# A change to a kernel

A Trainium2 kernel in Tile. Each change is traced through the code before it is run; then its result is given, and at the end why.

## The inputs

From the reference program:

~~~python
D_MODEL = 1024
BATCH = 1
SEQ = 512
DEPTH = 1
N_MEM = 256
XATTN_HEADS = 4
XATTN_HEAD_DIM = D_MODEL // XATTN_HEADS
D_FF = 2816
GLA_HEADS = 4
GLA_DK = 64
GLA_DV = 128
GLA_KEY_W = GLA_HEADS * GLA_DK
GLA_VAL_W = GLA_HEADS * GLA_DV
GATE_RANK = 16
GATE_TAU = 16.0
CHUNK = 64
CONV_W = 512
CONV_K = 3
D_MIX = GLA_VAL_W + CONV_W
EPS = 1e-6
IN_SPLITS = (GLA_KEY_W, GLA_KEY_W, GLA_VAL_W, GLA_VAL_W, GATE_RANK, GATE_RANK,
             CONV_W, CONV_W, CONV_W)
D_IN = sum(IN_SPLITS)
kernel_name = "hybrid_gla_shortconv_macaron_memxattn"
_drawn_inputs = setup_inputs
def setup_inputs(seed: int = 0) -> dict:
    key = jax.random.key(seed)
    ks = iter(jax.random.split(key, 40))
    def dense(shape, fan_in):
        return jax.random.normal(next(ks), shape, jnp.float32) * (fan_in ** -0.5)
    def gain(shape):
        return 1.0 + 0.02 * jax.random.normal(next(ks), shape, jnp.float32)
    def small(shape, scale=0.02, offset=0.0):
        return offset + scale * jax.random.normal(next(ks), shape, jnp.float32)
    L = DEPTH
    return {
        "x": jax.random.normal(next(ks), (BATCH, SEQ, D_MODEL), jnp.float32),
        "mem": jax.random.normal(next(ks), (BATCH, N_MEM, D_MODEL), jnp.float32),
        "ffn1_norm": gain((L, D_MODEL)),
        "ffn1_w_gate": dense((L, D_MODEL, D_FF), D_MODEL),
        "ffn1_w_up": dense((L, D_MODEL, D_FF), D_MODEL),
        "ffn1_w_down": dense((L, D_FF, D_MODEL), D_FF),
        "mix_norm": gain((L, D_MODEL)),
        "w_in": dense((L, D_MODEL, D_IN), D_MODEL),
        "gate_fwd_w": dense((L, GATE_RANK, GLA_KEY_W), GATE_RANK),
        "gate_fwd_b": small((L, GLA_KEY_W), 0.5, 1.0),
        "gate_bwd_w": dense((L, GATE_RANK, GLA_KEY_W), GATE_RANK),
        "gate_bwd_b": small((L, GLA_KEY_W), 0.5, 1.0),
        "gla_norm": gain((L, GLA_VAL_W)),
        "conv_w": dense((L, CONV_K, CONV_W), CONV_K),
        "conv_b": small((L, CONV_W)),
        "w_out": dense((L, D_MIX, D_MODEL), D_MIX),
        "xattn_norm": gain((L, D_MODEL)),
        "mem_norm": gain((L, D_MODEL)),
        "xattn_w_q": dense((L, D_MODEL, D_MODEL), D_MODEL),
        "xattn_w_kv": dense((L, D_MODEL, 2 * D_MODEL), D_MODEL),
        "xattn_w_o": dense((L, D_MODEL, D_MODEL), D_MODEL),
        "ffn2_norm": gain((L, D_MODEL)),
        "ffn2_w_gate": dense((L, D_MODEL, D_FF), D_MODEL),
        "ffn2_w_up": dense((L, D_MODEL, D_FF), D_MODEL),
        "ffn2_w_down": dense((L, D_FF, D_MODEL), D_FF),
        "final_norm": gain((D_MODEL,)),
    }
def setup_inputs(seed=0):
    import zlib
    import numpy as np
    out = dict(_drawn_inputs(seed))
    spreads = {}
    factors = {'ffn1_norm': 4.826,
     'gate_bwd_w': 2.696,
     'gla_norm': 8.0,
     'conv_b': 5.562,
     'xattn_norm': 8.0,
     'mem_norm': 8.0,
     'ffn2_norm': 8.0,
     'final_norm': 2.805}
    for name, (base, spread) in spreads.items():
        noise = np.random.default_rng([zlib.crc32(name.encode()), seed]).standard_normal(out[name].shape)
        drawn = base * np.exp(spread * noise) if base else spread * noise
        out[name] = __import__('jax').numpy.asarray(drawn.astype(out[name].dtype))
    for name, factor in factors.items():
        out[name] = (out[name] * factor).astype(out[name].dtype)
    return out
~~~

## The kernel

This version passes the check below.

~~~python
from contextlib import ExitStack
import concourse.bass as bass
import concourse.tile as tile
from concourse import mybir
from concourse.masks import make_identity
from concourse._compat import with_exitstack
F32 = mybir.dt.float32
F32R = mybir.dt.float32r
I32 = mybir.dt.int32
AF = mybir.ActivationFunctionType
ALU = mybir.AluOpType
AX = mybir.AxisListType
P = 128
T = 512
D = 1024
KD = D // P
DFF = 2816
KF = DFF // P
NM = 256
EPS = 1e-6
H = 4
NCH = 8
WARM = 10
AHEAD = 150
@with_exitstack
def layer_kernel(ctx: ExitStack, tc: tile.TileContext, t: dict, outT: bass.AP):
    nc = tc.nc
    const = ctx.enter_context(tc.tile_pool(name="const", bufs=1))
    resid = ctx.enter_context(tc.tile_pool(name="resid", bufs=1))
    wpool = ctx.enter_context(tc.tile_pool(name="wpool", bufs=2))
    act = ctx.enter_context(tc.tile_pool(name="act", bufs=1))
    tmp = ctx.enter_context(tc.tile_pool(name="tmp", bufs=2))
    small = ctx.enter_context(tc.tile_pool(name="small", bufs=2))
    psum = ctx.enter_context(tc.tile_pool(name="psum", bufs=8, space=bass.MemoryType.PSUM))
    def after(later, earlier):
        tc.add_manual_dep(later.ins, earlier.ins.name,
                          mybir.DependencyInfo(mybir.DependencyClass.NoSync, mybir.DependencyReason.DATA),
                          reason="order of the activation tables")
    def bank(name):
        return psum.tile([P, T], F32, tag="bank", name=name)
    def big(name, dt=F32):
        return act.tile([P, T], dt, tag="big", name=name, bufs=44)
    def unit(src, n, name):
        raw = wpool.tile([P, n], F32, tag="raw", name=f"raw_{name}", bufs=4)
        hi = wpool.tile([P, n], F32R, tag="whi", name=f"whi_{name}", bufs=3)
        lo = wpool.tile([P, n], F32R, tag="wlo", name=f"wlo_{name}", bufs=3)
        if src is not None:
            with tc.high_priority(AHEAD):
                nc.sync.dma_start(raw, src)
                wsplit(raw, hi, lo, slice(0, n))
            return hi, lo
        return raw, hi, lo
    def wsplit(raw, hi, lo, c):
        nc.scalar.activation(hi[:, c], raw[:, c], AF.Copy)
        nc.vector.tensor_tensor(lo[:, c], raw[:, c], hi[:, c].bitcast(F32), ALU.subtract)
    def mm3(ps, whi, wlo, xhi, xlo, start, stop):
        nc.tensor.matmul(ps, lhsT=whi, rhs=xhi, start=start, stop=False)
        nc.tensor.matmul(ps, lhsT=whi, rhs=xlo, start=False, stop=False)
        nc.tensor.matmul(ps, lhsT=wlo, rhs=xhi, start=False, stop=stop)
        tick()
    pend = []
    def tick():
        if pend:
            pend.pop(0)()
    def flush():
        while pend:
            pend.pop(0)()
    def mm_cols(ps, w, x, ks, first=True, last=True, tok=slice(0, T)):
        whi, wlo = w
        for n, (kw, kx) in enumerate(ks):
            c = slice(kw * P, (kw + 1) * P)
            mm3(ps, whi[:, c], wlo[:, c], x[kx][0][:, tok], x[kx][1][:, tok],
                first and n == 0, last and n == len(ks) - 1)
    ALL = [(k, k) for k in range(KD)]
    ones = const.tile([P, P], F32, name="ones")
    nc.gpsimd.memset(ones, 1.0)
    mhalf = const.tile([P, 4], F32, name="mhalf")
    nc.gpsimd.memset(mhalf, -0.5)
    first_table = small.tile([P, 4], F32, tag="warm", name="first_table", bufs=1)
    nc.scalar.activation(first_table, mhalf, AF.Silu)
    wps = bank("warm")
    for i in range(WARM):
        nc.tensor.matmul(wps[:, 0:P], lhsT=ones, rhs=ones, start=(i == 0), stop=(i == WARM - 1))
    onesr = const.tile([P, P], F32R, name="onesr")
    nc.scalar.activation(onesr, ones, AF.Copy)
    ident = const.tile([P, P], F32, name="ident")
    make_identity(nc, ident)
    gains = const.tile([P, 6, KD], F32, name="gains")
    headc = const.tile([P, 2 * H], F32, name="headc")
    convc = const.tile([P, 4, 4], F32, name="convc")
    G1, GMIX, GXA, GMEM, G2, GFIN = range(6)
    x = [resid.tile([P, T], F32, name=f"x{d}") for d in range(KD)]
    xs = [(resid.tile([P, T], F32R, name=f"xh{d}"), resid.tile([P, T], F32R, name=f"xl{d}"))
          for d in range(KD)]
    def split(src, hi, lo):
        nc.scalar.activation(hi, src, AF.Copy)
        nc.vector.tensor_tensor(lo, src, hi.bitcast(F32), ALU.subtract)
    def scaled_split(src, g, hi, lo):
        nc.scalar.activation(hi, src, AF.Copy, scale=g)
        nc.vector.scalar_tensor_tensor(lo, src, g, hi.bitcast(F32), ALU.mult, ALU.subtract)
    def rstd_tok(sq, n, width, name):
        ps = bank(f"rt_{name}")
        r = small.tile([P, n], F32, tag="rt", name=f"r_{name}", bufs=3)
        def one(i, m):
            nc.tensor.matmul(ps[:, i:i + 1], lhsT=sq[m][:, i * P:(i + 1) * P], rhs=ones[:, 0:1],
                             start=(i == 0 and m == 0), stop=(i == n - 1 and m == len(sq) - 1), skip_group_check=True)
        def rest():
            ms = small.tile([P, n], F32, tag="ms", name=f"ms_{name}")
            nc.vector.tensor_scalar(ms, ps[:, 0:n], 1.0 / width, EPS, ALU.mult, ALU.add)
            nc.gpsimd.tensor_tensor(r, ms, mhalf[:, 0:n], ALU.pow)
        todo = [[lambda i=i, m=m: one(i, m) for i in range(n)] for m in range(len(sq))]
        todo[-1].append(rest)
        return r, todo
    def spread(r, n, name, parts=2):
        flush()
        if parts == 1:
            ps = bank(f"sp_{name}")[:, 0:n * P]
            dg = tmp.tile([P, T], F32, tag="sq", name=f"dg_{name}", bufs=2)[:, 0:n * P]
            nc.vector.tensor_tensor(dg.rearrange("p (i c) -> p i c", c=P), ident.unsqueeze(1).broadcast_to([P, n, P]),
                                    r.unsqueeze(2).broadcast_to([P, n, P]), ALU.mult)
            nc.tensor.matmul(ps, lhsT=ones, rhs=dg, start=True, stop=True)
            return ps
        ps = bank(f"sp_{name}")[:, 0:n * P]
        rh = small.tile([P, n], F32R, tag="rh", name=f"rh_{name}")
        rl = small.tile([P, n], F32R, tag="rl", name=f"rl_{name}")
        nc.vector.tensor_copy(rh, r)
        nc.vector.tensor_tensor(rl, r, rh.bitcast(F32), ALU.subtract)
        for m, part in enumerate((rh, rl)):
            dg = tmp.tile([P, T], F32R, tag="sq", name=f"dg_{name}{m}", bufs=2)[:, 0:n * P]
            nc.vector.tensor_tensor(dg.rearrange("p (i c) -> p i c", c=P), ident.unsqueeze(1).broadcast_to([P, n, P]),
                                    part.bitcast(F32).unsqueeze(2).broadcast_to([P, n, P]), ALU.mult)
            nc.tensor.matmul(ps, lhsT=onesr, rhs=dg, start=(m == 0), stop=(m == 1))
        return ps
    class Norm:
        def __init__(self, gi, name):
            self.gi, self.name = gi, name
            self.ssq = tmp.tile([P, T], F32, tag="ssq", name=f"ssq_{name}", bufs=1)
        def scale(self, d):
            if self.gi != GFIN:
                scaled_split(x[d], gains[:, self.gi, d:d + 1], xs[d][0], xs[d][1])
        def square(self, d):
            if d == 0:
                nc.scalar.activation(self.ssq, x[d], AF.Square)
            else:
                sq = tmp.tile([P, T], F32, tag="sq", name=f"sq_{self.name}{d}", bufs=2)
                nc.scalar.activation(sq, x[d], AF.Square)
                nc.gpsimd.tensor_tensor(self.ssq, self.ssq, sq, ALU.add)
        def add(self, d):
            self.scale(d)
            self.square(d)
        def tok(self):
            self.r, todo = rstd_tok([self.ssq], 4, D, self.name)
            pend.extend(todo[0])
            return self.r
        def rows(self):
            ps = spread(self.r, 4, self.name)
            rstd = tmp.tile([P, T], F32, tag="rstd", name=f"rstd_{self.name}", bufs=1)
            nc.scalar.copy(rstd, ps)
            return rstd
    DOWN = ((0, 8), (8, 15), (15, KF))
    def first_units(wgu, norm):
        g, u = unit(None, D, "ga0"), unit(None, D, "ua0")
        for k in range(0, KD, 2):
            c = slice(k * P, (k + 2) * P)
            for d in (k, k + 1):
                nc.sync.dma_start(x[d], t["xT"][d * P:(d + 1) * P, :])
                if d == k:
                    nc.sync.dma_start(g[0][:, c], wgu[0, 0][:, c])
                else:
                    nc.sync.dma_start(u[0][:, c], wgu[0, 1][:, c])
        for k in range(0, KD, 2):
            c = slice(k * P, (k + 2) * P)
            norm.scale(k)
            wsplit(*g, c)
            wsplit(*u, c)
            norm.scale(k + 1)
        return g[1:], u[1:]
    def ffn(wgu, wd, norm, nxt, name, first=None):
        hs = []
        rstd = None
        def finish(f, pg, pu):
            a = tmp.tile([P, T], F32, tag="fa", name=f"fa_{name}{f}")
            nc.vector.tensor_tensor(a, pg, rstd, ALU.mult)
            s = tmp.tile([P, T], F32, tag="fs", name=f"fs_{name}{f}")
            nc.scalar.activation(s, a, AF.Silu)
            b = tmp.tile([P, T], F32, tag="fb", name=f"fb_{name}{f}")
            nc.vector.tensor_tensor(b, pu, rstd, ALU.mult)
            h = tmp.tile([P, T], F32, tag="fh", name=f"fh_{name}{f}")
            nc.gpsimd.tensor_tensor(h, s, b, ALU.mult)
            hh, hl = big(f"hh_{name}{f}", F32R), big(f"hl_{name}{f}", F32R)
            split(h, hh, hl)
            hs.append((hh, hl))
        waiting = []
        wait = 1 if first is None else 2
        for f in range(KF):
            pg, pu = bank(f"pg_{name}{f}"), bank(f"pu_{name}{f}")
            if f == 0 and first is not None:
                g, u = first
                for k in range(KD):
                    mm_cols(pg, g, xs, [(k, k)], k == 0, k == KD - 1)
                    mm_cols(pu, u, xs, [(k, k)], k == 0, k == KD - 1)
                for d in range(KD):
                    norm.square(d)
            else:
                if f == wait:
                    norm.tok()
                mm_cols(pg, unit(wgu[f, 0], D, f"g{name}{f}"), xs, ALL)
                flush()
                mm_cols(pu, unit(wgu[f, 1], D, f"u{name}{f}"), xs, ALL)
                if f == wait:
                    rstd = norm.rows()
            waiting.append((f, pg, pu))
            if rstd is not None:
                for w in waiting:
                    finish(*w)
                waiting = []
        for d in range(KD):
            us = [unit(wd[d, :, k0 * P:k1 * P], (k1 - k0) * P, f"d{name}{d}{k0}") for k0, k1 in DOWN]
            if nxt is None and d == KD - 1:
                finale(us, hs)
                return
            ps = bank(f"pd_{name}{d}")
            for u, (k0, k1) in zip(us, DOWN):
                mm_cols(ps, u, hs, [(k - k0, k) for k in range(k0, k1)], k0 == 0, k1 == KF)
            nc.vector.scalar_tensor_tensor(x[d], ps, 0.5, x[d], ALU.mult, ALU.add)
            (nxt or nf).add(d)
    def finale(us, hs):
        last = KD - 1
        half = T // 2
        toks = [slice(i * half, (i + 1) * half) for i in range(2)]
        sq = [tmp.tile([P, T], F32, tag="sq", name=f"sq_f{i}", bufs=2)[:, 0:half] for i in range(2)]
        parts = [rstd_tok([nf.ssq[:, tok], sq[i]], half // P, D, f"f{i}") for i, tok in enumerate(toks)]
        for i, tok in enumerate(toks):
            y = [tmp.tile([P, T], F32, tag=("fa", "fb", "fs", "fh")[d], name=f"y{d}_{i}") for d in range(KD // 2)]
            def gain(d, tok=tok, y=y):
                nc.scalar.activation(y[d // 2][:, (d % 2) * half:(d % 2 + 1) * half], x[d][:, tok], AF.Copy,
                                     scale=gains[:, GFIN, d:d + 1])
            def out(i=i, tok=tok, y=y):
                ps = spread(parts[i][0], half // P, f"f{i}", 1)
                for d in range(KD // 2):
                    nc.vector.tensor_tensor(y[d].rearrange("p (e c) -> p e c", c=half),
                                            y[d].rearrange("p (e c) -> p e c", c=half),
                                            ps.unsqueeze(1).broadcast_to([P, 2, half]), ALU.mult)
                    nc.sync.dma_start(outT[2 * d * P:2 * (d + 1) * P, tok].rearrange("(e p) c -> p e c", p=P),
                                      y[d].rearrange("p (e c) -> p e c", c=half))
            for d in range(last):
                gain(d)
            ps = bank(f"pd_f{i}")[:, 0:half]
            if i == 0:
                pend.extend([lambda: None] * 10 + parts[0][1][0] + parts[1][1][0])
            for u, (k0, k1) in zip(us, DOWN):
                mm_cols(ps, u, hs, [(k - k0, k) for k in range(k0, k1)], k0 == 0, k1 == KF, tok)
            nc.vector.scalar_tensor_tensor(x[last][:, tok], ps, 0.5, x[last][:, tok], ALU.mult, ALU.add)
            nc.vector.tensor_tensor(sq[i], x[last][:, tok], x[last][:, tok], ALU.mult)
            gain(last)
            if i == 0:
                pend.extend([lambda: None] * 3 + parts[0][1][1] + [lambda: None] * 7 + [out])
            else:
                flush()
                for f in parts[1][1][1]:
                    f()
                out()
    nc.scalar.dma_start(gains, t["gains"])
    n1 = Norm(G1, "n1")
    first = first_units(t["w1gu"], n1)
    nmix = Norm(GMIX, "nmix")
    ffn(t["w1gu"], t["w1d"], n1, nmix, "a", first)
    win = t["win"]
    NP = H // 2
    DIRS = range(2)
    nc.sync.dma_start(headc, t["headc"])
    nc.sync.dma_start(convc, t["convc"])
    gbias = const.tile([P, 2 * NP], F32, name="gbias")
    for r in DIRS:
        for hh in range(2):
            nc.sync.dma_start(gbias[hh * 64:(hh + 1) * 64, r * NP:(r + 1) * NP],
                              t["headc"][r * 64:(r + 1) * 64, hh:H:2])
    gatew = big("gatew")[0:32, :]
    for r in DIRS:
        nc.sync.dma_start(gatew[:, r * NP * P:(r + 1) * NP * P].rearrange("p (h c) -> p h c", c=64),
                          t["gatew"].rearrange("p (h r c) -> p r h c", r=2, c=64)[:, r])
    gh, gl = big("gh", F32R)[0:32, :], big("gl", F32R)[0:32, :]
    split(gatew, gh, gl)
    mraw = [big(f"mraw{i}") for i in range(KD // 2)]
    for i in range(KD // 2):
        nc.sync.dma_start(mraw[i], t["memT"][i])
    mf = const.tile([P, P], F32, name="mf")
    mb = const.tile([P, P], F32, name="mb")
    nc.gpsimd.memset(mf, 1.0)
    nc.gpsimd.memset(mb, 1.0)
    nc.gpsimd.affine_select(mf, mf, pattern=[[1, P]], compare_op=ALU.is_ge, fill=0.0, base=0, channel_multiplier=-1)
    nc.gpsimd.affine_select(mb, mb, pattern=[[-1, P]], compare_op=ALU.is_ge, fill=0.0, base=0, channel_multiplier=1)
    nc.gpsimd.memset(mf[0:64, 64:128], 0.0)
    nc.gpsimd.memset(mb[64:128, 0:64], 0.0)
    rst = [big(f"rst{r}") for r in DIRS]
    for r, first_of in enumerate((0, 63)):
        nc.gpsimd.memset(rst[r], 1.0)
        nc.gpsimd.memset(rst[r][:, first_of:T:64], 0.0)
    VK = {0: (256, 4), 1: (288, 3)}
    vps = {}
    def vz(part, at=None, then=None):
        width, per = VK[part]
        for i in range(4):
            if part == 0:
                if i % 2 == 0:
                    vb = bank(f"vps0{i}")
                vps[0, i] = vb[:, (i % 2) * width:(i % 2 + 1) * width]
            else:
                vps[1, i] = bank(f"vps1{i}")[:, 0:width]
        for j, src in enumerate(win[f"v{part}"]):
            n = min(per, KD - j * per)
            whi, wlo = unit(src[:, 0:n * width], n * width, f"wv{part}{j}")
            for kk in range(n):
                k = j * per + kk
                if k == at:
                    then()
                c = slice(kk * width, (kk + 1) * width)
                for i in range(4):
                    tk = slice(i * P, (i + 1) * P)
                    st = k == 0 and (part == 1 or i % 2 == 0)
                    for m, (xv, wv) in enumerate(((0, whi), (0, wlo), (1, whi))):
                        nc.tensor.matmul(vps[part, i], lhsT=xs[k][xv][:, tk], rhs=wv[:, c], start=st and m == 0,
                                         stop=(k == KD - 1 and m == 2), skip_group_check=True)
                    tick()
    vz(1, 4, nmix.tok)
    rtok = nmix.r
    v = [big(f"v{i}") for i in range(4)]
    zn = small.tile([P, 4, 32], F32, tag="zn", name="zn", bufs=1)
    flush()
    for i in range(4):
        nc.vector.tensor_scalar_mul(zn[:, i, :], vps[1, i][:, 256:288], rtok[:, i:i + 1])
    rstd = nmix.rows()
    for i in range(4):
        nc.vector.tensor_scalar_mul(v[i][:, 256:512], vps[1, i][:, 0:256], rtok[:, i:i + 1])
    q2 = [big(f"q2_{j}") for j in range(NP)]
    k2 = [big(f"k2_{j}") for j in range(NP)]
    def qk(dst, key, j, sc, between=None):
        ps = bank(f"{key}ps{j}")
        w = unit(win[key][j], D, f"w{key}{j}")
        mm_cols(ps, w, xs, ALL[:4], True, False)
        if between:
            between()
        mm_cols(ps, w, xs, ALL[4:], False, True)
        nc.vector.scalar_tensor_tensor(dst[j], ps, sc, rstd, ALU.mult, ALU.mult)
    zh = tmp.tile([32, T], F32R, tag="fa", name="zh")
    zl = tmp.tile([32, T], F32R, tag="fa", name="zl")
    def turn_z():
        zps = bank("zps")
        for i in range(4):
            nc.tensor.transpose(zps[0:32, i * P:(i + 1) * P], zn[:, i, :], ident)
        nc.scalar.copy(zh, zps[0:32, :])
        nc.vector.tensor_tensor(zl, zps[0:32, :], zh.bitcast(F32), ALU.subtract)
    GT = [(r, j) for j in range(NP) for r in DIRS]
    lgs, ts, lns = {}, {}, []
    def gates():
        for r, j in GT:
            ps = bank(f"gps{r}{j}")
            n = r * NP + j
            c = slice(n * P, (n + 1) * P)
            mm3(ps, gh[:, c], gl[:, c], zh, zl, True, True)
            ta = big(f"ta{r}{j}")
            nc.scalar.activation(ta, ps, AF.Abs, bias=gbias[:, n:n + 1])
            mn = big(f"mn{r}{j}")
            nc.vector.tensor_scalar(mn, ps, gbias[:, n:n + 1], 0.0, ALU.add, ALU.min)
            lgs[r, j] = mn
            ts[r, j] = ta
        exps = [nc.scalar.activation(ts[g], ts[g], AF.Exp, scale=-1.0) for g in GT]
        lns.extend(nc.scalar.activation(ts[g], ts[g], AF.Ln, bias=1.0) for g in GT)
        for ln in lns:
            for e in exps:
                after(ln, e)
        for g in GT:
            nc.vector.tensor_tensor(lgs[g], lgs[g], ts[g], ALU.subtract)
    qk(q2, "q", 0, 0.125, turn_z)
    qk(q2, "q", 1, 0.125, gates)
    qin, kin, kst, dec = {}, {}, {}, {}
    def gate(r, j):
        bc, lg = ts[r, j], lgs[r, j]
        if r == 0:
            nc.vector.tensor_tensor_scan(bc, rst[0], lg, 0.0, ALU.mult, ALU.add)
        else:
            nc.vector.tensor_tensor_scan(bc[:, ::-1], rst[1][:, ::-1], lg[:, ::-1], 0.0, ALU.mult, ALU.add)
        last_of = 63 if r == 0 else 0
        blh = small.tile([P, NCH], F32, tag="bl", name=f"bl{r}{j}", bufs=4)
        nc.vector.tensor_copy(blh, bc[:, last_of:T:64])
        nc.vector.tensor_tensor(lg.rearrange("p (n c) -> p n c", c=64), blh.unsqueeze(2).broadcast_to([P, NCH, 64]),
                                bc.rearrange("p (n c) -> p n c", c=64), ALU.subtract)
        dh = small.tile([P, NCH], F32, tag="dec", name=f"dec{r}{j}", bufs=4)
        e1 = big(f"e1{r}{j}")
        e = nc.scalar.activation(e1, bc, AF.Exp, scale=1.0 / 16.0)
        for ln in lns:
            after(e, ln)
        nc.scalar.activation(lg, lg, AF.Exp, scale=1.0 / 16.0)
        nc.scalar.activation(bc, bc, AF.Exp, scale=-1.0 / 16.0)
        nc.scalar.activation(dh, blh, AF.Exp, scale=1.0 / 16.0)
        dec[r, j] = dh
        nc.vector.tensor_tensor(lg, k2[j], lg, ALU.mult)
        kst[r, j] = lg
        nc.gpsimd.tensor_tensor(bc, k2[j], bc, ALU.mult)
        kin[r, j] = bc
        nc.gpsimd.tensor_tensor(e1, q2[j], e1, ALU.mult)
        qin[r, j] = e1
    qk(k2, "k", 0, 1.0)
    qk(k2, "k", 1, 1.0)
    gate(0, 0)
    vz(0)
    for i in range(4):
        nc.vector.tensor_scalar_mul(v[i][:, 0:256], vps[0, i], rtok[:, i:i + 1])
    gate(1, 0)
    ROWS = [slice(0, 64), slice(64, 128)]
    sr = []
    mixed = [None] * KD
    def gla(j):
        Ss = {}
        def S(r, rows, n):
            return Ss[r][n // 4][rows, (n % 4) * P:(n % 4 + 1) * P]
        for r in DIRS:
            tp = bank(f"tp{r}{j}")
            for i in range(4):
                nc.tensor.transpose(tp[:, i * P:(i + 1) * P], kst[r, j][:, i * P:(i + 1) * P], ident)
            kn = big(f"kn{r}{j}")
            nc.scalar.copy(kn, tp)
            Ss[r] = [big(f"S{r}{j}{i}") for i in range(2)]
            order = list(range(NCH)) if r == 0 else list(range(NCH))[::-1]
            nc.gpsimd.memset(S(r, slice(0, P), order[0]), 0.0)
            yield
            dS = [bank(f"dS{r}{j}{i}") for i in range(2)]
            for n in order:
                tk = ROWS[n % 2]
                for hh in range(2):
                    h = 2 * j + hh
                    nc.tensor.matmul(dS[n % 2][ROWS[hh], (n // 2) * P:(n // 2 + 1) * P],
                                     lhsT=kn[tk, (n // 2) * P + hh * 64:(n // 2) * P + (hh + 1) * 64],
                                     rhs=v[n // 2][tk, h * P:(h + 1) * P],
                                     start=n in order[:2], stop=n in order[-2:], skip_group_check=True)
            def ds(n):
                return dS[n % 2][:, (n // 2) * P:(n // 2 + 1) * P]
            full = slice(0, P)
            nc.vector.tensor_copy(S(r, full, order[1]), ds(order[0]))
            for a, b in zip(order[1:], order[2:]):
                nc.vector.scalar_tensor_tensor(S(r, full, b), S(r, full, a), dec[r, j][:, a:a + 1], ds(a),
                                               ALU.mult, ALU.add)
            yield
        aps = [[bank(f"ap{j}{hh}{r}") for r in DIRS] for hh in range(2)]
        for i in range(4):
            c = slice(i * P, (i + 1) * P)
            for r in DIRS:
                for hh in range(2):
                    nc.tensor.matmul(aps[hh][r][:, c], lhsT=kin[r, j][ROWS[hh], c], rhs=qin[r, j][ROWS[hh], c],
                                     start=(i == 0), stop=(i == 3), skip_group_check=True)
        atts = []
        for hh in range(2):
            att = big(f"att{j}{hh}")
            nc.gpsimd.memset(att, 0.0)
            def put(mask, src):
                nc.vector.copy_predicated(att.rearrange("p (i c) -> p i c", c=P),
                                          mask.bitcast(I32).unsqueeze(1).broadcast_to([P, 4, P]),
                                          src.rearrange("p (i c) -> p i c", c=P))
            put(mb, aps[hh][1])
            both = big(f"both{j}{hh}")
            nc.vector.tensor_tensor(both, aps[hh][0], att, ALU.add)
            put(mf, both)
            atts.append(att)
        yield
        ops = [bank(f"ops{j}{hh}") for hh in range(2)]
        for hh in range(2):
            h = 2 * j + hh
            for i in range(4):
                c = slice(i * P, (i + 1) * P)
                nc.tensor.matmul(ops[hh][:, c], lhsT=v[i][:, h * P:(h + 1) * P], rhs=atts[hh][:, c],
                                 start=(i == 0), stop=False, skip_group_check=True)
        for n in range(NCH):
            c = slice(n * 64, (n + 1) * 64)
            for r in DIRS:
                for hh in range(2):
                    nc.tensor.matmul(ops[hh][:, c], lhsT=S(r, ROWS[hh], n), rhs=qin[r, j][ROWS[hh], c],
                                     start=False, stop=(n == NCH - 1 and r == 1), skip_group_check=True)
        os, sqs = [], []
        for hh in range(2):
            sq = big(f"osq{j}{hh}")
            nc.scalar.activation(sq, ops[hh], AF.Square)
            o = big(f"o{j}{hh}")
            nc.vector.tensor_copy(o, ops[hh])
            os.append(o)
            sqs.append(sq)
        yield
        rs = []
        for hh in range(2):
            r_, todo = rstd_tok([sqs[hh]], 4, P, f"o{j}{hh}")
            pend.extend(todo[0])
            rs.append(r_)
        yield
        for hh in range(2):
            nc.gpsimd.tensor_tensor(os[hh], os[hh], sr[2 * j + hh], ALU.mult)
        for hh in range(2):
            h = 2 * j + hh
            ps = spread(rs[hh], 4, f"o{h}")
            nc.vector.scalar_tensor_tensor(os[hh], os[hh], headc[:, H + h:H + h + 1], ps, ALU.mult, ALU.mult)
            ah, al = big(f"ah{h}", F32R), big(f"al{h}", F32R)
            split(os[hh], ah, al)
            mixed[h] = (ah, al)
            yield
    rstd2 = big("rstd2")
    nc.vector.tensor_tensor(rstd2, rstd, rstd, ALU.mult)
    def conv(j):
        cps = bank(f"cps{j}")
        mm_cols(cps, unit(win["c"][j], D, f"wc{j}"), xs, ALL)
        cs = tmp.tile([P, T], F32, tag="fa", name=f"cs{j}")
        nc.vector.tensor_tensor(cs, cps, rstd2, ALU.mult)
        yield
        xps = bank(f"xps{j}")
        mm_cols(xps, unit(win["x"][j], D, f"wx{j}"), xs, ALL)
        u = tmp.tile([P, T], F32, tag="fh", name=f"u{j}")
        nc.vector.tensor_tensor(u, xps, cs, ALU.mult)
        cv = tmp.tile([P, T], F32, tag="fb", name=f"cv{j}")
        nc.scalar.activation(cv, u, AF.Identity, scale=convc[:, j, 1:2], bias=convc[:, j, 3:4])
        nc.vector.scalar_tensor_tensor(cv[:, 1:T], u[:, 0:T - 1], convc[:, j, 0:1], cv[:, 1:T], ALU.mult, ALU.add)
        nc.vector.scalar_tensor_tensor(cv[:, 0:T - 1], u[:, 1:T], convc[:, j, 2:3], cv[:, 0:T - 1], ALU.mult, ALU.add)
        nc.gpsimd.tensor_tensor(cv, cv, rstd, ALU.mult)
        yield
        bps = bank(f"bps{j}")
        mm_cols(bps, unit(win["b"][j], D, f"wb{j}"), xs, ALL)
        bs = tmp.tile([P, T], F32, tag="fs", name=f"bs{j}")
        nc.vector.tensor_tensor(bs, bps, cv, ALU.mult)
        ch, cl = big(f"ch{j}", F32R), big(f"cl{j}", F32R)
        split(bs, ch, cl)
        mixed[4 + j] = (ch, cl)
        yield
    mem = {}
    def mem_squares():
        mssq = big("mssq")
        nc.scalar.activation(mssq, mraw[0], AF.Square)
        for i in range(1, KD // 2):
            sq = tmp.tile([P, T], F32, tag="sq", name=f"msq{i}", bufs=2)
            nc.scalar.activation(sq, mraw[i], AF.Square)
            nc.vector.tensor_tensor(mssq, mssq, sq, ALU.add)
        r_, todo = rstd_tok([mssq[:, 0:NM], mssq[:, NM:2 * NM]], 2, D, "mem")
        for part in todo:
            pend.extend(part)
        mem["r"] = r_
    def mem_rows():
        mem["rows"] = big("mr")[:, 0:NM]
        nc.scalar.copy(mem["rows"], spread(mem["r"], 2, "mem"))
    ms = []
    def mem_split(d):
        raw = mraw[d // 2][:, (d % 2) * NM:(d % 2 + 1) * NM]
        f = tmp.tile([P, T], F32, tag="fa", name=f"mf{d}")[:, 0:NM]
        nc.vector.scalar_tensor_tensor(f, raw, gains[:, GMEM, d:d + 1], mem["rows"], ALU.mult, ALU.mult)
        m2 = big(f"mem{d}", F32R)
        split(f, m2[:, 0:NM], m2[:, NM:2 * NM])
        ms.append(m2)
    def evict_split(ps, hi, lo):
        nc.scalar.activation(hi, ps, AF.Copy)
        nc.vector.tensor_tensor(lo, ps, hi.bitcast(F32), ALU.subtract)
    mk = []
    def mem_keys():
        for n in range(KD):
            ps = bank(f"mkps{n}")
            whi, wlo = unit(t["wk"][n], D, f"wk{n}")
            for k in range(KD):
                c = slice(k * P, (k + 1) * P)
                mm3(ps[:, 0:NM], whi[:, c], wlo[:, c], ms[k][:, 0:NM], ms[k][:, NM:2 * NM], k == 0, k == KD - 1)
            m2 = big(f"mk{n}", F32R)
            evict_split(ps[:, 0:NM], m2[:, 0:NM], m2[:, NM:2 * NM])
            mk.append(m2)
            yield
    mv = []
    def mem_values():
        mvp = [[bank(f"mvp{i}{c}") for c in range(2)] for i in range(2)]
        for k in range(KD):
            whi, wlo = unit(t["wv"][k], D, f"wmv{k}")
            for i in range(2):
                for c in range(2):
                    cs = slice(c * T, (c + 1) * T)
                    mh, ml = ms[k][:, i * P:(i + 1) * P], ms[k][:, NM + i * P:NM + (i + 1) * P]
                    nc.tensor.matmul(mvp[i][c], lhsT=mh, rhs=whi[:, cs], start=(k == 0), stop=False)
                    nc.tensor.matmul(mvp[i][c], lhsT=mh, rhs=wlo[:, cs], start=False, stop=False)
                    nc.tensor.matmul(mvp[i][c], lhsT=ml, rhs=whi[:, cs], start=False, stop=(k == KD - 1))
                    tick()
            if k < KD - 1:
                yield
        for i in range(2):
            row = []
            for c in range(2):
                vh, vl = big(f"mvh{i}{c}", F32R), big(f"mvl{i}{c}", F32R)
                evict_split(mvp[i][c], vh, vl)
                row.append((vh, vl))
            mv.append(row)
        yield
    def silu_r():
        for h in range(H):
            rps = bank(f"rps{h}")
            mm_cols(rps, unit(win["r"][h], D, f"wr{h}"), xs, ALL)
            a = tmp.tile([P, T], F32, tag="fa", name=f"ra{h}")
            nc.vector.tensor_tensor(a, rps, rstd, ALU.mult)
            s = big(f"rs{h}")
            nc.scalar.activation(s, a, AF.Silu)
            sr.append(s)
            yield
    def chain(gens):
        for g in gens:
            yield from g
    g0, g1 = gla(0), gla(1)
    cv = chain(conv(j) for j in range(4))
    rr, kk = silu_r(), mem_keys()
    next(cv)
    next(g0)
    next(cv)
    next(g0)
    gate(0, 1)
    next(g0)
    next(cv)
    next(g0)
    gate(1, 1)
    next(cv)
    next(g0)
    mem_squares()
    next(cv)
    next(g0)
    mem_rows()
    next(cv)
    for h in range(H):
        next(rr)
        if h == 0:
            next(g1)
        if h == 1:
            next(g1)
            next(g1)
        if h == 2:
            next(g1)
        mem_split(2 * h)
        mem_split(2 * h + 1)
    next(g0)
    next(kk)
    next(g1)
    next(kk)
    next(g0)
    next(g0)
    next(kk)
    next(g1)
    next(cv)
    next(g1)
    next(cv)
    next(cv)
    next(g1)
    next(g1)
    for _ in cv:
        pass
    for _ in kk:
        pass
    for _ in mem_values():
        pass
    def project(w, src, order, nxt, name):
        for d in range(KD):
            ps = bank(f"pp_{name}{d}")
            mm_cols(ps, unit(w[d], D, f"{name}{d}"), src, order)
            nc.vector.tensor_tensor(x[d], ps, x[d], ALU.add)
            nxt.add(d)
    nxa = Norm(GXA, "nxa")
    project(t["wout"], mixed, [(i, (i + 4) % KD) for i in range(KD)], nxa, "wo")
    sc = small.tile([P, 4], F32, tag="sc", name="sc", bufs=1)
    qx = []
    def queries(n):
        ps = bank(f"qxps{n}")
        mm_cols(ps, unit(t["wq"][n], D, f"wq{n}"), xs, ALL)
        qh, ql = big(f"qxh{n}", F32R), big(f"qxl{n}", F32R)
        nc.scalar.activation(qh, ps, AF.Copy)
        nc.vector.tensor_tensor(ql, ps, qh.bitcast(F32), ALU.subtract)
        qx.append((qh, ql))
    p_t = {}
    def scores(h):
        pe2 = [big(f"pe{h}{i}") for i in range(2)]
        p_t[h] = [pe2[i // 2][:, (i % 2) * NM:(i % 2 + 1) * NM] for i in range(4)]
        for i in range(4):
            sp = bank(f"sp{h}{i}")
            tk = slice(i * P, (i + 1) * P)
            for j in range(2):
                n = 2 * h + j
                kh, kl = mk[n][:, 0:NM], mk[n][:, NM:2 * NM]
                nc.tensor.matmul(sp[:, 0:NM], lhsT=qx[n][0][:, tk], rhs=kh, start=(j == 0), stop=False)
                nc.tensor.matmul(sp[:, 0:NM], lhsT=qx[n][0][:, tk], rhs=kl, start=False, stop=False)
                nc.tensor.matmul(sp[:, 0:NM], lhsT=qx[n][1][:, tk], rhs=kh, start=False, stop=(j == 1))
            pe = p_t[h][i]
            mx = small.tile([P, 1], F32, tag="mx", name=f"mx{h}{i}", bufs=4)
            nc.vector.reduce_max(mx, sp[:, 0:NM], AX.X)
            nb = small.tile([P, 1], F32, tag="nb", name=f"nb{h}{i}", bufs=4)
            nc.vector.scalar_tensor_tensor(nb, mx, -1.0, sc[:, i:i + 1], ALU.mult, ALU.mult)
            sm = small.tile([P, 1], F32, tag="sm", name=f"sm{h}{i}", bufs=4)
            nc.scalar.activation(pe, sp[:, 0:NM], AF.Exp, scale=sc[:, i:i + 1], bias=nb, accum_out=sm)
            ri = small.tile([P, 1], F32, tag="ri", name=f"ri{h}{i}", bufs=4)
            nc.vector.reciprocal(ri, sm)
            nc.vector.tensor_scalar_mul(pe, pe, ri)
    pts = {}
    def turn(h):
        pts[h] = []
        for m in range(2):
            tp = bank(f"xtp{h}{m}")
            for i in range(4):
                nc.tensor.transpose(tp[:, i * P:(i + 1) * P], p_t[h][i][:, m * P:(m + 1) * P], ident)
            ph, pl = big(f"pth{h}{m}", F32R), big(f"ptl{h}{m}", F32R)
            nc.scalar.activation(ph, tp, AF.Copy)
            nc.vector.tensor_tensor(pl, tp, ph.bitcast(F32), ALU.subtract)
            pts[h].append((ph, pl))
    xo = []
    def values(h):
        for j in range(2):
            n = 2 * h + j
            op = bank(f"xop{n}")
            for m in range(2):
                cs = slice((n % 4) * P, (n % 4 + 1) * P)
                vh, vl = mv[m][n // 4]
                mm3(op, vh[:, cs], vl[:, cs], pts[h][m][0], pts[h][m][1], m == 0, m == 1)
            oh, ol = big(f"xoh{n}", F32R), big(f"xol{n}", F32R)
            nc.scalar.activation(oh, op, AF.Copy)
            nc.vector.tensor_tensor(ol, op, oh.bitcast(F32), ALU.subtract)
            xo.append((oh, ol))
    queries(0)
    rx = nxa.tok()
    queries(1)
    nc.vector.tensor_scalar_mul(sc, rx, 1.0 / 16.0)
    for h in range(1, H):
        queries(2 * h)
        scores(h - 1)
        queries(2 * h + 1)
        turn(h - 1)
        if h > 1:
            values(h - 2)
    scores(H - 1)
    values(H - 2)
    n2 = Norm(G2, "n2")
    early = 2
    wo = []
    for d in range(early):
        wo.append((bank(f"pp_wx{d}"), unit(t["wxo"][d], D, f"wx{d}")))
        mm_cols(wo[d][0], wo[d][1], xo, ALL[:6], True, False)
    turn(H - 1)
    wo.append((bank(f"pp_wx{early}"), unit(t["wxo"][early], D, f"wx{early}")))
    mm_cols(wo[early][0], wo[early][1], xo, ALL[:6], True, False)
    values(H - 1)
    for d in range(KD):
        if d < len(wo):
            ps = wo[d][0]
            mm_cols(ps, wo[d][1], xo, ALL[6:], False, True)
        else:
            ps = bank(f"pp_wx{d}")
            mm_cols(ps, unit(t["wxo"][d], D, f"wx{d}"), xo, ALL)
        nc.vector.tensor_tensor(x[d], ps, x[d], ALU.add)
        n2.add(d)
    nf = Norm(GFIN, "nf")
    ffn(t["w2gu"], t["w2d"], n2, None, "b")
def _cols(w):
    k, n = w.shape
    return w.reshape(k // P, P, n // P, P).transpose(2, 1, 0, 3).reshape(n // P, P, k)
def _rows(w, g):
    k, n = w.shape
    return w.reshape(k // (P * g), g, P, n).transpose(0, 2, 1, 3).reshape(k // (P * g), P, g * n)
def _layout(i):
    import numpy as np
    a = {}
    a["xT"] = i["x"][0].T
    a["memT"] = i["mem"][0].T.reshape(KD // 2, 2, P, NM).transpose(0, 2, 1, 3).reshape(KD // 2, P, 2 * NM)
    g = [i["ffn1_norm"][0], i["mix_norm"][0], i["xattn_norm"][0], i["mem_norm"][0], i["ffn2_norm"][0], i["final_norm"]]
    a["gains"] = np.stack(g).reshape(6, KD, P).transpose(2, 0, 1)
    for n, f in (("1", "ffn1"), ("2", "ffn2")):
        a[f"w{n}gu"] = np.stack([_cols(i[f"{f}_w_gate"][0]), _cols(i[f"{f}_w_up"][0])], axis=1)
        a[f"w{n}d"] = _cols(i[f"{f}_w_down"][0])
    w = i["w_in"][0]
    a["win_q"], a["win_k"] = _cols(w[:, 0:256]), _cols(w[:, 256:512])
    a["win_r"] = _cols(w[:, 1024:1536])
    a["win_v0"] = _rows(w[:, 512:768], 4)
    vz = np.zeros((D + P, 288), w.dtype)
    vz[:D] = w[:, np.r_[768:1024, 1536:1568]]
    a["win_v1"] = _rows(vz, 3)
    a["win_b"], a["win_c"], a["win_x"] = (_cols(w[:, s:s + 512]) for s in (1568, 2080, 2592))
    gw = np.zeros((32, H, 2, 64), w.dtype)
    gw[0:16, :, 0, :] = i["gate_fwd_w"][0].reshape(16, H, 64)
    gw[16:32, :, 1, :] = i["gate_bwd_w"][0].reshape(16, H, 64)
    a["gatew"] = gw.reshape(32, H * P)
    gb = np.concatenate([i["gate_fwd_b"][0].reshape(H, 64), i["gate_bwd_b"][0].reshape(H, 64)], axis=1)
    a["headc"] = np.concatenate([gb.T, i["gla_norm"][0].reshape(H, P).T], axis=1)
    cv = np.concatenate([i["conv_w"][0], i["conv_b"]], axis=0)
    a["convc"] = cv.reshape(4, 4, P).transpose(2, 1, 0)
    a["wout"] = _cols(i["w_out"][0][np.r_[512:1024, 0:512]])
    a["wq"], a["wxo"] = _cols(i["xattn_w_q"][0]), _cols(i["xattn_w_o"][0])
    a["wk"], a["wv"] = _cols(i["xattn_w_kv"][0][:, :D]), _rows(i["xattn_w_kv"][0][:, D:], 1)
    return {k: np.ascontiguousarray(v) for k, v in a.items()}
def kernel(**inputs):
    import numpy as np
    import concourse.bacc as bacc
    from concourse.bass_utils import run_bass_kernel_spmd
    arrays = _layout({k: np.asarray(v) for k, v in inputs.items()})
    nc = bacc.Bacc("TRN2", target_bir_lowering=False, num_devices=1)
    aps = {n: nc.dram_tensor(f"in_{n}", a.shape, mybir.dt.from_np(a.dtype), kind="ExternalInput").ap()
           for n, a in arrays.items()}
    aps["win"] = {n[4:]: aps[n] for n in arrays if n.startswith("win_")}
    out = nc.dram_tensor("out_T", (D, T), F32, kind="ExternalOutput").ap()
    with tile.TileContext(nc) as tc:
        layer_kernel(tc, aps, out)
    r = run_bass_kernel_spmd(nc, [{f"in_{n}": a for n, a in arrays.items()}], core_ids=[0])
    return np.ascontiguousarray(r.results[0]["out_T"].T)[None]
~~~

## The check

Each version is built for the chip and then run in the instruction-level simulator with its race detector on. The run must end, and the outputs must be finite and agree with the reference within bounds. A version can fail by a data race, a semaphore race, a deadlock, NaN or inf, wrong values, a read of memory that it has not written, or a refusal by the build. The simulator fills memory that was never written with NaN and refuses most reads of bytes that still belong to an earlier tile. Tile gives a tile its slot at its first write; tiles of one tag take their slots in the order in which the code first writes them, while other ready work may be reordered; a deadlock over slots is found when the kernel is built.

## Change 1, to the kernel above

~~~diff
--- before.py
+++ after.py
@@ -74,8 +74,9 @@
     ALL = [(k, k) for k in range(KD)]
     ones = const.tile([P, P], F32, name="ones")
     nc.gpsimd.memset(ones, 1.0)
-    mhalf = const.tile([P, 4], F32, name="mhalf")
-    nc.gpsimd.memset(mhalf, -0.5)
+    mhalf8 = const.tile([P, 8], F32, name="mhalf")
+    nc.gpsimd.memset(mhalf8, -0.5)
+    mhalf = mhalf8[:, 0:4]
     first_table = small.tile([P, 4], F32, tag="warm", name="first_table", bufs=1)
     nc.scalar.activation(first_table, mhalf, AF.Silu)
     wps = bank("warm")
@@ -290,8 +291,11 @@
     nc.gpsimd.memset(mb, 1.0)
     nc.gpsimd.affine_select(mf, mf, pattern=[[1, P]], compare_op=ALU.is_ge, fill=0.0, base=0, channel_multiplier=-1)
     nc.gpsimd.affine_select(mb, mb, pattern=[[-1, P]], compare_op=ALU.is_ge, fill=0.0, base=0, channel_multiplier=1)
-    nc.gpsimd.memset(mf[0:64, 64:128], 0.0)
-    nc.gpsimd.memset(mb[64:128, 0:64], 0.0)
+    mdiag = const.tile([P, 2, 64], F32, name="mdiag")
+    for r, mask in enumerate((mf, mb)):
+        for p in range(2):
+            blk = slice(p * 64, (p + 1) * 64)
+            nc.vector.tensor_copy(mdiag[blk, r, :], mask[blk, blk])
     rst = [big(f"rst{r}") for r in DIRS]
     for r, first_of in enumerate((0, 63)):
         nc.gpsimd.memset(rst[r], 1.0)
@@ -441,65 +445,103 @@
                 nc.vector.scalar_tensor_tensor(S(r, full, b), S(r, full, a), dec[r, j][:, a:a + 1], ds(a),
                                                ALU.mult, ALU.add)
             yield
-        aps = [[bank(f"ap{j}{hh}{r}") for r in DIRS] for hh in range(2)]
+        aps = [bank(f"ap{j}{hh}") for hh in range(2)]
+        both = []
+        for hh in range(2):
+            bt = big(f"both{j}{hh}")
+            nc.gpsimd.memset(bt, 0.0)
+            both.append(bt)
+        HALF = T // 2
+        for r in DIRS:
+            for i in range(4):
+                for p in range(2):
+                    c = slice(i * P + p * 64, i * P + (p + 1) * 64)
+                    for hh in range(2):
+                        nc.tensor.matmul(aps[hh][ROWS[p], r * HALF + i * 64:r * HALF + (i + 1) * 64],
+                                         lhsT=kin[r, j][ROWS[hh], c], rhs=qin[r, j][ROWS[hh], c],
+                                         start=(r == 0 and i == 0), stop=(r == 1 and i == 3), skip_group_check=True)
+        att = big(f"att{j}")
+        for hh in range(2):
+            nc.vector.copy_predicated(both[hh].rearrange("p (r i c) -> p r i c", r=2, c=64),
+                                      mdiag.bitcast(I32).unsqueeze(2).broadcast_to([P, 2, 4, 64]),
+                                      aps[hh].rearrange("p (r i c) -> p r i c", r=2, c=64))
+            nc.vector.tensor_tensor(att[:, hh * HALF:(hh + 1) * HALF], both[hh][:, 0:HALF], both[hh][:, HALF:T],
+                                    ALU.add)
+        yield
+        ops = [bank(f"ops{j}{p}") for p in range(2)]
+        def oc(hh, i):
+            return slice(hh * HALF + i * 64, hh * HALF + (i + 1) * 64)
         for i in range(4):
-            c = slice(i * P, (i + 1) * P)
-            for r in DIRS:
-                for hh in range(2):
-                    nc.tensor.matmul(aps[hh][r][:, c], lhsT=kin[r, j][ROWS[hh], c], rhs=qin[r, j][ROWS[hh], c],
-                                     start=(i == 0), stop=(i == 3), skip_group_check=True)
-        atts = []
+            for hh in range(2):
+                h = 2 * j + hh
+                for p in range(2):
+                    nc.tensor.matmul(ops[p][:, oc(hh, i)], lhsT=v[i][ROWS[p], h * P:(h + 1) * P],
+                                     rhs=att[ROWS[p], oc(hh, i)], start=(i == 0 and hh == 0), stop=False,
+                                     skip_group_check=True)
+        def states(same):
+            for i in range(4):
+                for r in DIRS:
+                    for hh in range(2):
+                        p = hh if same else 1 - hh
+                        n = 2 * i + p
+                        nc.tensor.matmul(ops[p][:, oc(hh, i)], lhsT=S(r, ROWS[hh], n),
+                                         rhs=qin[r, j][ROWS[hh], n * 64:(n + 1) * 64], start=False,
+                                         stop=(not same and i == 3 and r == 1), skip_group_check=True)
+        states(True)
+        seen = small.tile([P, 2], F32, tag="seen", name=f"seen{j}")
+        for p in range(2):
+            nc.vector.tensor_copy(seen[:, p:p + 1], ops[p][:, T - 1:T])
+        yield
+        states(False)
+        os, sqs = [], []
         for hh in range(2):
-            att = big(f"att{j}{hh}")
-            nc.gpsimd.memset(att, 0.0)
-            def put(mask, src):
-                nc.vector.copy_predicated(att.rearrange("p (i c) -> p i c", c=P),
-                                          mask.bitcast(I32).unsqueeze(1).broadcast_to([P, 4, P]),
-                                          src.rearrange("p (i c) -> p i c", c=P))
-            put(mb, aps[hh][1])
-            both = big(f"both{j}{hh}")
-            nc.vector.tensor_tensor(both, aps[hh][0], att, ALU.add)
-            put(mf, both)
-            atts.append(att)
-        yield
-        ops = [bank(f"ops{j}{hh}") for hh in range(2)]
+            sq, o = big(f"osq{j}{hh}"), big(f"o{j}{hh}")
+            for p in range(2):
+                def tok_(t_):
+                    return t_.rearrange("p (i q c) -> p i q c", q=2, c=64)[:, :, p, :]
+                src = ops[p][:, hh * HALF:(hh + 1) * HALF].rearrange("p (i c) -> p i c", c=64)
+                nc.scalar.activation(tok_(sq), src, AF.Square)
+                nc.vector.tensor_tensor(tok_(o), src, tok_(sr[2 * j + hh]), ALU.mult)
+            os.append(o)
+            sqs.append(sq)
+        yield
+        rps = bank(f"rt_o{j}")
+        r8 = small.tile([P, 8], F32, tag="rt", name=f"r_o{j}", bufs=3)
+        def sums(hh, i):
+            nc.tensor.matmul(rps[:, hh * 4 + i:hh * 4 + i + 1], lhsT=sqs[hh][:, i * P:(i + 1) * P],
+                             rhs=ones[:, 0:1], start=(hh == 0 and i == 0), stop=(hh == 1 and i == 3),
+                             skip_group_check=True)
+        def roots():
+            ms = small.tile([P, 8], F32, tag="ms", name=f"ms_o{j}")
+            nc.vector.tensor_scalar(ms, rps[:, 0:8], 1.0 / P, EPS, ALU.mult, ALU.add)
+            nc.gpsimd.tensor_tensor(r8, ms, mhalf8, ALU.pow)
+        pend.extend([lambda hh=hh, i=i: sums(hh, i) for hh in range(2) for i in range(4)] + [roots])
+        yield
+        flush()
+        rh = small.tile([P, 8], F32R, tag="rh", name=f"rh_o{j}")
+        rl = small.tile([P, 8], F32R, tag="rl", name=f"rl_o{j}")
+        nc.vector.tensor_copy(rh, r8)
+        nc.vector.tensor_tensor(rl, r8, rh.bitcast(F32), ALU.subtract)
+        dgs = []
+        for hh in range(2):
+            for m, part in enumerate((rh, rl)):
+                dg = big(f"dg_o{j}{hh}{m}", F32R)
+                nc.vector.tensor_tensor(dg.rearrange("p (i c) -> p i c", c=P),
+                                        ident.unsqueeze(1).broadcast_to([P, 4, P]),
+                                        part[:, hh * 4:hh * 4 + 4].bitcast(F32).unsqueeze(2).broadcast_to([P, 4, P]),
+                                        ALU.mult)
+                dgs.append(dg)
+        yield
         for hh in range(2):
             h = 2 * j + hh
-            for i in range(4):
-                c = slice(i * P, (i + 1) * P)
-                nc.tensor.matmul(ops[hh][:, c], lhsT=v[i][:, h * P:(h + 1) * P], rhs=atts[hh][:, c],
-                                 start=(i == 0), stop=False, skip_group_check=True)
-        for n in range(NCH):
-            c = slice(n * 64, (n + 1) * 64)
-            for r in DIRS:
-                for hh in range(2):
-                    nc.tensor.matmul(ops[hh][:, c], lhsT=S(r, ROWS[hh], n), rhs=qin[r, j][ROWS[hh], c],
-                                     start=False, stop=(n == NCH - 1 and r == 1), skip_group_check=True)
-        os, sqs = [], []
-        for hh in range(2):
-            sq = big(f"osq{j}{hh}")
-            nc.scalar.activation(sq, ops[hh], AF.Square)
-            o = big(f"o{j}{hh}")
-            nc.vector.tensor_copy(o, ops[hh])
-            os.append(o)
-            sqs.append(sq)
-        yield
-        rs = []
-        for hh in range(2):
-            r_, todo = rstd_tok([sqs[hh]], 4, P, f"o{j}{hh}")
-            pend.extend(todo[0])
-            rs.append(r_)
-        yield
-        for hh in range(2):
-            nc.gpsimd.tensor_tensor(os[hh], os[hh], sr[2 * j + hh], ALU.mult)
-        for hh in range(2):
-            h = 2 * j + hh
-            ps = spread(rs[hh], 4, f"o{h}")
+            ps = bank(f"sp_o{h}")
+            for m in range(2):
+                nc.tensor.matmul(ps, lhsT=onesr, rhs=dgs[2 * hh + m], start=(m == 0), stop=(m == 1))
             nc.vector.scalar_tensor_tensor(os[hh], os[hh], headc[:, H + h:H + h + 1], ps, ALU.mult, ALU.mult)
             ah, al = big(f"ah{h}", F32R), big(f"al{h}", F32R)
             split(os[hh], ah, al)
             mixed[h] = (ah, al)
-            yield
+        yield
     rstd2 = big("rstd2")
     nc.vector.tensor_tensor(rstd2, rstd, rstd, ALU.mult)
     def conv(j):
@@ -612,37 +654,44 @@
     next(cv)
     next(g0)
     gate(1, 1)
-    next(cv)
-    next(g0)
+    next(rr)
+    next(g0)
+    next(rr)
     mem_squares()
     next(cv)
     next(g0)
+    next(cv)
     mem_rows()
+    next(g0)
+    next(g1)
     next(cv)
-    for h in range(H):
-        next(rr)
-        if h == 0:
-            next(g1)
-        if h == 1:
-            next(g1)
-            next(g1)
-        if h == 2:
-            next(g1)
-        mem_split(2 * h)
-        mem_split(2 * h + 1)
-    next(g0)
+    next(g0)
+    mem_split(0)
+    mem_split(1)
+    next(g1)
+    next(rr)
+    mem_split(2)
+    mem_split(3)
+    next(g0)
+    next(g1)
+    next(g1)
+    next(rr)
+    next(g0)
+    mem_split(4)
+    mem_split(5)
+    next(g1)
+    next(cv)
+    next(g1)
+    next(cv)
+    next(g1)
+    mem_split(6)
+    mem_split(7)
+    next(g1)
+    for _ in range(3):
+        next(kk)
+    next(g1)
     next(kk)
-    next(g1)
     next(kk)
-    next(g0)
-    next(g0)
-    next(kk)
-    next(g1)
-    next(cv)
-    next(g1)
-    next(cv)
-    next(cv)
-    next(g1)
     next(g1)
     for _ in cv:
         pass
~~~

### Trace

1. Hunks in order.
- `mhalf8` [P,8] is memset to -0.5, and `mhalf` is its first 4 columns.
- The two mask memsets go. `mdiag` [P,2,64] takes the diagonal blocks of `mf` and `mb`.
- `aps` shrinks to 2 banks holding 64x64 blocks. `both` (2 big) and `att` (1 big) are masked and summed.
- `ops[p]` is split by chunk parity, with `states(True)`, `seen`, a yield, then `states(False)`. `sr` is read earlier.
- `rps`, `r8`, `rh`, `rl` and four `dg` big tiles replace `rstd_tok` and `spread`.
- The driver is reordered.

2. Generator trips. `gla` now yields at 1 (kn r0), 2 (S r0), 3 (kn r1), 4 (S r1), 5 (att), 6 (seen), 7 (os), 8 (pend), 9 (dgs), 10 (mixed).
- g0 gets 4 calls before `gate(1, 1)`, then 6: after rr0, after cv4, after `mem_rows`, after cv6, after `mem_split(3)`, after rr3. Total 10.
- g1 calls: 1 after g0's 7th, 2 after `mem_split(1)`, 3 and 4 after g0's 9th, 5 after `mem_split(5)`, 6 after cv7, 7 after cv8, 8 after `mem_split(7)`, 9 after three kk, 10 after two more. Total 10, so all four `mixed[h]` are set.
- rr gets 4 calls. No generator is overrun.

3. Are names set before use? g0's 7th trip reads `sr[0]` and `sr[1]`; two `next(rr)` precede it. g1's 7th reads `sr[2]` and `sr[3]`; rr3 ran before g0's 10th. `mem_rows` flushes through `spread`, and precedes `mem_split(0)`. `ms` holds 8 entries before the first `next(kk)`. `roots` writes `r8` by `flush()` at the latest, ahead of `tensor_copy(rh, r8)`. All are in place.

4. Masks and scores. `mdiag[blk, r, :]` copies `mask[blk, blk]` on equal partitions, and each diagonal block keeps its triangle. Forward keeps key ≤ query, backward keeps key ≥ query. The diagonal gets both terms through `both[:, 0:HALF] + both[:, HALF:T]`, and the old code also summed both there. `both` is zeroed in full first. `aps[hh]` is written on 128 partitions by 2×4×64 = 512 columns. `start` fires at r=0, i=0 for p=0 (quadrants 0-1) and p=1 (quadrants 2-3). The Trainium skill, "PSUM — Partial Sum Buffer", says a first matmul clears bits over bank × written quadrants only, so later columns overwrite. Bank hh is written only from row tile `ROWS[hh]`.

5. `ops` accumulation. Bank p starts once, at i=0, hh=0, over 128 partitions, and the other seven column groups overwrite. Chunk n = 2i+p has keys `v[i][ROWS[p]]` and `att[ROWS[p], oc(hh,i)]`, which match. At i=3, p=1, hh=0: n=7, `qin` columns 448:512, output columns 192:256. Each (p,hh) pair gets both directions exactly once across the two `states` calls. `tok_` maps (i,p,c) to token i·128+p·64+c, which is correct. `sq` is taken before the `sr` product, as before.

6. Do two row tiles write one bank unordered? The same page warns of this collision. The v matmuls and `states(True)` write bank p from `ROWS[p]` only. `states(False)` writes bank p from `ROWS[1-p]`. The copy `tensor_copy(seen[:, p:p + 1], ops[p][:, T - 1:T])` reads bank p after all earlier writes to it, since Tile serializes two engines on one bank of a tensor. The first `states(False)` write to bank p then waits on that read. This chain closes the collision. Column 511 is written at hh=1, i=3 in both banks, so the read is of written data.

7. Operands. `copy_predicated` takes `mdiag` from partition 0 with a PSUM source, and its 3 free dims [2,4,64] fit a 4-D pattern. The `tok_(o)` product has one PSUM input. `pow` runs on GpSimd with SBUF `ms` and `mhalf8`. `dg` is an F32R output from VectorE, the form `spread` uses. The [P, 8] tiles of tags rt, ms, rh and rl take 32 bytes, and `mdiag` adds 512 bytes; the growth is small.

8. PSUM slots, 8. `ops0` (2 banks) lives from g0's 6th trip to its 7th, across cv5 and the `spread` of `mem_rows`. Those banks are freed by readers traced before `states(False)`. `rt_mem` is finished by ticks in cv4. `mem_values` holds 4 banks with nothing else long-lived. The peak stays under 8.

9. The `big` tag, 44 slots, first written in code order. After `gate(1, 1)` the candidates are mraw 4, v 4, rstd2 1, gate tiles 12 and S0 4. `kst[.,0]` (2) are freed after their transposes. q2, k2, rst, kn, gatew, gh and gl are dead. ch0 and cl0 add 2. Live: 4+4+1+10+4+2 = 25.
- rr0: 26. g0 trip 5 adds both 2 and att 1 (29), then frees both and `kin[.,0]` (25).
- rr1: 26. mssq comes and goes. g0 trip 6 frees att: 25. mr: 26.
- g0 trip 7: osq and o add 4 (30). S0 4, qin 2 and sr 2 are freed by readers in this trip: 22.
- g1 trip 1: kn +1, kst −1, S +1: 23. cv6: 25. `mem_split` 0 and 1: +2 −1 = 26.
- g1 trip 2: +1 −1 = 26. rr2: 27, and its ticks free osq: 25. Splits 2 and 3: 26.
- g0 trip 9: dg +4 = 30. g1 trips 3 and 4: net +1, 31. rr3: 32.
- g0 trip 10: ah and al +4, dg −4, o −2: 30. Splits 4 and 5: 31.
- g1 trip 5: 34, then 30. Trip 6: att and v are freed, 25. Trip 7: +4 −8 = 21.
- Splits 6 and 7: +2, with mraw and mr freed, 21. Three kk: 24, osq freed: 22. dg: 26. Two kk: 28. Trip 10: 26.
- The rest: conv +4, rstd2 −1, mk +3 = 32. mv +8 = 40 with ms still held; ms is released after the last `mem_values` matmul, giving 32.
The peak is 40 of 44, and the final set is the same as before.

10. Small and tmp tags. rt (3 slots): `rtok` is dead after the v scaling, then r_mem, r_o0 and r_o1 follow, each with its readers traced before the next but one. rh and rl (2 slots): rh_mem, rh_o0, rh_o1, each read at once. Tag fa: cs1 is held from cv4 to cv5 with no other fa write between. cs2 is held from cv7 to cv8, also with none. Tag fb: cv1 is held from cv5 to cv6, and cv2 from cv8 to the tail loop. `rstd` (1 slot) is not reallocated until the second ffn. The `pend` queue: g0's sums are queued after cv6 and ticked in rr2. Their bank `rt_o0` gets its slot at its first write, and `roots` follows within nine ticks.

11. Weighing. Values, written-bits, name order and slot counts each close. The riskiest new access is `states(False)` writing `ops[p]` from the other row tile, closed by the `seen` copy from each bank. No fault was found, so the forecast is a pass.

Verdict before the run: it passes the check (chance of passing: 77 in 100).

### Result

The version passed the check. It also gave the right result on a Trainium2 chip.

## Why change 1 passed

A near version failed with a data race:

~~~text
PsumBankConflict: PSUM bank conflict (core 0): PE WRITE(ops01_3460) and the earlier PE WRITE(ops01_3460) both use PSUM bank 4, partitions 0-31, and nothing orders them: the earlier instruction is PE instruction #2162 and engine PE is only synchronized with PE instructions through #2102. PSUM collision: two Tensor Engine matmuls from different row tiles (stationary operands at SBUF partitions 64 and 0, tiling mode 64x128) write the same PSUM bank quadrant (partitions 0-127 and 0-127) without ordering. The PE array runs different row tiles of one tiling mode concurrently; on trn2 this is NRT error 1004 (PSUM_COLLISION) at 4 or more fp32 columns per matmul and silently wrong sums at 1-2 columns [cut]
~~~

From that version to this one:

~~~diff
--- before.py
+++ after.py
@@ -479,7 +479,5 @@
                                      rhs=att[ROWS[p], oc(hh, i)], start=(i == 0 and hh == 0), stop=False,
                                      skip_group_check=True)
-        last = []
-        for same in (True, False):
-            now = []
+        def states(same):
             for i in range(4):
                 for r in DIRS:
@@ -487,13 +485,13 @@
                         p = hh if same else 1 - hh
                         n = 2 * i + p
-                        now.append(nc.tensor.matmul(ops[p][:, oc(hh, i)], lhsT=S(r, ROWS[hh], n),
-                                                    rhs=qin[r, j][ROWS[hh], n * 64:(n + 1) * 64], start=False,
-                                                    stop=(not same and i == 3 and r == 1), skip_group_check=True))
-            for m in now[:2]:
-                for e in last:
-                    tc.add_manual_dep(m.ins, e.ins.name,
-                                      mybir.DependencyInfo(mybir.DependencyClass.Sync, mybir.DependencyReason.DATA),
-                                      reason="the other row tile of this bank")
-            last = now[-2:]
+                        nc.tensor.matmul(ops[p][:, oc(hh, i)], lhsT=S(r, ROWS[hh], n),
+                                         rhs=qin[r, j][ROWS[hh], n * 64:(n + 1) * 64], start=False,
+                                         stop=(not same and i == 3 and r == 1), skip_group_check=True)
+        states(True)
+        seen = small.tile([P, 2], F32, tag="seen", name=f"seen{j}")
+        for p in range(2):
+            nc.vector.tensor_copy(seen[:, p:p + 1], ops[p][:, T - 1:T])
+        yield
+        states(False)
         os, sqs = [], []
         for hh in range(2):
@@ -668,7 +666,7 @@
     next(g1)
     next(cv)
+    next(g0)
     mem_split(0)
     mem_split(1)
-    next(g0)
     next(g1)
     next(rr)
@@ -679,4 +677,5 @@
     next(g1)
     next(rr)
+    next(g0)
     mem_split(4)
     mem_split(5)
@@ -685,4 +684,5 @@
     next(g1)
     next(cv)
+    next(g1)
     mem_split(6)
     mem_split(7)
~~~

The weakest place is `ops[p]`. The `v` matmuls and `states(True)` write bank p from row tile `ROWS[p]`, and `states(False)` writes the same bank from `ROWS[1 - p]`. The Trainium skill, "PSUM — Partial Sum Buffer", states that writes from different row tiles of one tiling mode into one bank quadrant collide and that software must order them. The message gives the same rule.

The line that holds it is `nc.vector.tensor_copy(seen[:, p:p + 1], ops[p][:, T - 1:T])`. Tile orders two engines on one bank of a tile. The VectorE read therefore waits for the earlier matmuls to complete, and the first `states(False)` write waits for that read.

The near version had the same matmuls but no such read. It had only `add_manual_dep` edges from `now[:2]` to `last`, TensorE to TensorE. The message names `ops01_3460`, which is j=0, p=1, with stationary operands at partitions 64 and 0. PE was synchronized only through #2102, short of the earlier #2162. The pair is likely a `ROWS[1]` write and an early `same=False` write from `ROWS[0]`. The manual edges likely produced no completion wait. The near version on a chip: not run.

The trace in hindsight. Step 6 decided it: it found the two row tiles on `ops[p]` and closed them with the `seen` copy.

Step 10's "`roots` follows within nine ticks" for `rt_o0` holds as a bound, but no ninth tick issues it. g1's second trip has no `tick()`, and rr2 gives 8 ticks, which issue the 8 `sums`. `roots` is issued by `flush()` in g0's 9th trip.

Step 7 rested the F32R `dg` on the form in `spread`, and step 8 gave "under 8" without a bank sum. Step 8's "Those banks are freed by readers traced before `states(False)`" is true only of the banks of cv5 and of `spread`; the reads that free the `ops0` banks, the `Square` and the `sr` product, come after `states(False)`. The passing build settles operand legality and the slot counts. The generator counts (10 and 10) and the `big` bound of 40 of 44 recount correctly for the part from `gate(1, 1)` through `mem_values`; each unchanged `ffn` fills all 44 slots with `hs`.

To carry over. When a change makes matmuls from two row tiles of one tiling mode write one PSUM bank quadrant, check for an explicit drain or a completion wait between the two groups on each bank, such as another engine's read of that bank; in the near version a manual dependency between TensorE instructions did not supply one.
